# A change to a kernel

A Trainium2 kernel in Tile. Each change is traced through the code before it is run; then its result is given, and at the end why.

## The inputs

From the reference program:

~~~python
D_MODEL = 2048
BATCH = 1
SEQ = 256
DEPTH = 1
D_HEAD = 128
NSA_HEADS = 8
NSA_KV_GROUPS = 2
NSA_Q_PER_KV = NSA_HEADS // NSA_KV_GROUPS
SB_HEADS = 8
MIX_WIDTH = (NSA_HEADS + SB_HEADS) * D_HEAD
NSA_KV_WIDTH = NSA_KV_GROUPS * D_HEAD
IN_WIDTHS = (NSA_HEADS * D_HEAD,) + (NSA_KV_WIDTH,) * 6 + (NSA_HEADS * 3,) + (SB_HEADS * D_HEAD,) * 3
IN_COLS = sum(IN_WIDTHS)
CMP_LEN = 32
CMP_STRIDE = 16
SEL_LEN = 64
SEL_TOPK = 16
WINDOW = 512
Q_BLOCK = 128
T5_BUCKETS = 32
T5_MAX_DIST = 128
N_MEM = 256
MEM_HEADS = 4
MEM_HEAD_DIM = 128
PEER_N_KEYS = 128
PEER_N_EXPERTS = PEER_N_KEYS * PEER_N_KEYS
PEER_HEADS = 8
PEER_TOPK = 16
PEER_D_KEY = 256
PEER_TOK_BLOCK = 128
RMS_EPS = 1e-6
NEG_INF = -1e30
BIG = 1e9
kernel_name = 'hybrid_nsa_stickbreak_peer'
_drawn_inputs = setup_inputs
def setup_inputs(seed: int = 0) -> dict:
    key = jax.random.key(seed)
    ks = jax.random.split(key, 24)
    def nrm(k, shape, scale):
        return jax.random.normal(k, shape, jnp.float32) * scale
    def gain(k, shape):
        return 1.0 + 0.02 * jax.random.normal(k, shape, jnp.float32)
    L = DEPTH
    return {
        'x': nrm(ks[0], (BATCH, SEQ, D_MODEL), 1.0),
        'mem': nrm(ks[1], (BATCH, N_MEM, D_MODEL), 1.0),
        't5_table': nrm(ks[2], (T5_BUCKETS, NSA_HEADS), 0.2),
        'norm_mix': gain(ks[3], (L, D_MODEL)),
        'w_in': nrm(ks[4], (L, D_MODEL, IN_COLS), D_MODEL ** -0.5),
        'cmp_pos_k': nrm(ks[5], (L, CMP_LEN, D_HEAD), 0.02),
        'cmp_w1_k': nrm(ks[6], (L, CMP_LEN * D_HEAD, D_HEAD), (CMP_LEN * D_HEAD) ** -0.5),
        'cmp_w2_k': nrm(ks[7], (L, D_HEAD, D_HEAD), D_HEAD ** -0.5),
        'cmp_pos_v': nrm(ks[8], (L, CMP_LEN, D_HEAD), 0.02),
        'cmp_w1_v': nrm(ks[9], (L, CMP_LEN * D_HEAD, D_HEAD), (CMP_LEN * D_HEAD) ** -0.5),
        'cmp_w2_v': nrm(ks[10], (L, D_HEAD, D_HEAD), D_HEAD ** -0.5),
        'w_out': nrm(ks[11], (L, MIX_WIDTH, D_MODEL), MIX_WIDTH ** -0.5),
        'norm_mem_q': gain(ks[12], (L, D_MODEL)),
        'norm_mem_kv': gain(ks[13], (L, D_MODEL)),
        'w_mem_q': nrm(ks[14], (L, D_MODEL, MEM_HEADS * MEM_HEAD_DIM), D_MODEL ** -0.5),
        'w_mem_k': nrm(ks[15], (L, D_MODEL, MEM_HEADS * MEM_HEAD_DIM), D_MODEL ** -0.5),
        'w_mem_v': nrm(ks[16], (L, D_MODEL, MEM_HEADS * MEM_HEAD_DIM), D_MODEL ** -0.5),
        'w_mem_o': nrm(ks[17], (L, MEM_HEADS * MEM_HEAD_DIM, D_MODEL), (MEM_HEADS * MEM_HEAD_DIM) ** -0.5),
        'norm_ffn': gain(ks[18], (L, D_MODEL)),
        'peer_w_q': nrm(ks[19], (L, D_MODEL, PEER_HEADS * PEER_D_KEY), D_MODEL ** -0.5),
        'peer_sub_keys': nrm(ks[20], (L, PEER_HEADS, 2, PEER_N_KEYS, PEER_D_KEY // 2), (PEER_D_KEY // 2) ** -0.5),
        'peer_u': nrm(ks[21], (L, PEER_N_EXPERTS, D_MODEL), D_MODEL ** -0.5),
        'peer_v': nrm(ks[22], (L, PEER_N_EXPERTS, D_MODEL), (PEER_HEADS * PEER_TOPK) ** -0.5),
        'norm_final': gain(ks[23], (D_MODEL,)),
    }
def setup_inputs(seed=0):
    import zlib
    import numpy as np
    out = dict(_drawn_inputs(seed))
    spreads = {}
    factors = {'norm_mix': 5.058,
     'cmp_pos_k': 8.0,
     'cmp_pos_v': 8.0,
     'norm_mem_q': 8.0,
     'norm_mem_kv': 8.0,
     'norm_ffn': 54.727,
     'norm_final': 8.292}
    for name, (base, spread) in spreads.items():
        noise = np.random.default_rng([zlib.crc32(name.encode()), seed]).standard_normal(out[name].shape)
        drawn = base * np.exp(spread * noise) if base else spread * noise
        out[name] = __import__('jax').numpy.asarray(drawn.astype(out[name].dtype))
    for name, factor in factors.items():
        out[name] = (out[name] * factor).astype(out[name].dtype)
    return out
~~~

## The kernel

This version passes the check below. Parts that the changes do not touch are left out, as marked.

~~~python
import math
from contextlib import ExitStack
import numpy as np
import concourse.bass as bass
import concourse.tile as tile
from concourse import mybir
F32 = mybir.dt.float32
F32R = mybir.dt.float32r
U32 = mybir.dt.uint32
BF16 = mybir.dt.bfloat16
SYNC = mybir.DependencyInfo(mybir.DependencyClass.Sync, mybir.DependencyReason.DATA)
AF = mybir.ActivationFunctionType
ALU = mybir.AluOpType
AX = mybir.AxisListType
T = 256
D = 2048
KD = D // 128
# ... lines 18 to 24 left out
GROUP = 8
# ... lines 26 to 34 left out
class Layer:
# ... lines 36 to 40 left out
        t = self.st.tile([128, 4 * W], F32, tag="raw", name="raw", bufs=RAW)[:, :HALF]
# ... lines 42 to 45 left out
    def parts(self, raw, eng=None):
        nc = self.nc
        hi = self.st.tile([128, HALF], F32R, tag="hi", name="hi", bufs=HI)
        nc.scalar.activation(hi, raw, AF.Copy)
        lo = self.st.tile([128, HALF], F32R, tag="lo", name="lo", bufs=LO)
        self.last_lo = (eng or nc.vector).tensor_tensor(out=lo, in0=raw, in1=hi.bitcast(F32), op=ALU.subtract)
        return hi, lo
    def scaled(self, raw, val):
        nc = self.nc
        hi = self.st.tile([128, HALF], F32R, tag="hi", name="hi", bufs=HI)
        nc.scalar.activation(hi, raw, AF.Copy, scale=val)
        lo = self.st.tile([128, HALF], F32R, tag="lo", name="lo", bufs=LO)
        self.last_lo = nc.vector.scalar_tensor_tensor(lo, raw, val, hi.bitcast(F32), op0=ALU.mult, op1=ALU.subtract)
        return hi, lo
    def fm_mm(self, ps, hi, lo, pair, ks, first, last, m=128):
        mm = self.nc.tensor.matmul
        for n, k in enumerate(ks):
            mm(ps, hi[:, n * m:(n + 1) * m], pair[:, k, :], start=first and n == 0, stop=False)
# ... lines 64 to 75 left out
    def fm_block(self, tiles, pair, engs=(None, None)):
# ... lines 77 to 88 left out
    def join(self, ps, out):
        nc = self.nc
        nc.scalar.activation(out, ps[:, T:], AF.Copy)
        nc.vector.tensor_add(out, out, ps[:, :T])
    def acc(self, shape):
        return self.accp.tile(shape, F32, tag="acc", name="acc", bufs=3)
    def tm_block(self, tiles, pair, hook=None):
# ... lines 96 to 114 left out
    def make_pair(self, pair, k, src, g):
        nc = self.nc
        nc.scalar.activation(pair[:, k, :T], src, AF.Copy, scale=g)
# ... lines 118 to 134 left out
    def square_sum(self, src, ssq, first, pool):
# ... lines 136 to 139 left out
        if first:
# ... lines 141 to 144 left out
    def run(self):
        nc, tc, a = self.nc, self.tc, self.a
        with ExitStack() as top:
            enter = top.enter_context
            self.accs = ExitStack()
            self.accp = self.accs.enter_context(tc.tile_pool(name="accp", bufs=3, space=bass.MemoryType.PSUM))
            self.cst = enter(tc.tile_pool(name="cst", bufs=1))
            self.dram = enter(tc.tile_pool(name="dram", bufs=1, space=bass.MemoryType.DRAM))
            self.st = enter(tc.tile_pool(name="st", bufs=1))
            self.pb = enter(tc.tile_pool(name="pb", bufs=1))
# ... lines 155 to 158 left out
            self.gs = c.tile([128, 4, KD], F32, name="gs")
            self.rstd = c.tile([128, T], F32, name="rstd")
            self.rstd_c = c.tile([128, 2], F32, name="rstd_c")
            nc.gpsimd.dma_start(self.gs, a["gains"])
# ... lines 163 to 165 left out
            self.hres = self.dram.tile([128, KD, T], F32, name="hres")
# ... lines 167 to 172 left out
    def front(self):
        nc, tc, a = self.nc, self.tc, self.a
        with ExitStack() as es:
# ... lines 176 to 185 left out
            def mem_pair(q):
# ... lines 187 to 191 left out
                for k in range(2 * q, 2 * q + 2):
                    self.make_pair(pair, k, memT[:, k, :], self.gs[:, 1, k:k + 1])
# ... lines 194 to 197 left out
            for tb in range(2):
                nc.scalar.activation(vm[:, tb, :], p[tb], AF.Copy)
            xp = self.pb.tile([128, KD, 2 * T], F32R, tag="pairb", name="pair_x")
            ssq_m, ssq = ssq, fp.tile([128, T], F32, tag="half", name="ssq_x", bufs=2)
            xT = fp.tile([128, KD, T], F32, tag="big", name="xT")
            for b in range(4):
                xs = xT[:, b * 4:(b + 1) * 4, :]
                nc.sync.dma_start(xs, a["xT"][:, b * 4:(b + 1) * 4, :])
# ... lines 206 to 209 left out
                for n in range(4):
                    k = b * 4 + n
                    self.make_pair(xp, k, xs[:, n, :], self.gs[:, 0, k:k + 1])
                self.join(p, kmT[:, b, :])
                self.square_sum(xs, ssq, b == 0, fp)
# ... lines 215 to 233 left out
            def clear(n=1, after=None):
                for _ in range(min(n, len(todo))):
                    dst = todo.pop(0)
                    ins = nc.gpsimd.dma_start(dst, zero[:, :dst.shape[2]].unsqueeze(1).to_broadcast(list(dst.shape)))
                    tc.add_manual_dep(ins.ins, (after or self.last_lo).ins.name, SYNC, reason="not ahead of the loads")
# ... lines 239 to 260 left out
            for tb in range(2):
                nc.scalar.activation(vt[:, tb, :], p[tb], AF.Copy, scale=rstd_t[:, tb:tb + 1])
# ... lines 263 to 270 left out
            for cb in range(2):
                p = self.tm_block([a["w_vsb"][cb, q] for q in range(8)], xp)
                for tb in range(2):
                    nc.scalar.activation(v_sb[:, tb, cb * 512:(cb + 1) * 512], p[tb], AF.Copy,
                                         scale=rstd_t[:, tb:tb + 1])
# ... lines 276 to 294 left out
            hp = self.pb.tile([128, KD, 2 * T], F32R, tag="pairb", name="pair_h")
            for b in range(KD):
                p = self.fm_block(a["w_out"][b], op)
                t = fp.tile([128, T], F32, tag="half", name="half", bufs=2)
                nc.scalar.activation(t, p[:, T:], AF.Copy)
# ... lines 300 to 303 left out
                self.make_pair(hp, b, hT[:, b, :], self.gs[:, 2, b:b + 1])
# ... lines 305 to 308 left out
            scale = fp.tile([128, 2], F32, name="scale_q")
            self.rstd_columns(ssq, scale)
            nc.vector.tensor_scalar_mul(scale, scale, SCALE)
            neg = fp.tile([128, 2], F32, name="scale_n")
            nc.vector.tensor_scalar_mul(neg, scale, -1.0)
            om = fp.tile([128, 4, 2 * T], F32R, tag="om", name="pair_om")
            qms = []
            for h in range(4):
# ... lines 317 to 319 left out
                self.mem_head(h, qm, scale, neg, kmT, vm, om)
            ssq = self.rstd
            self.x3 = self.pb.tile([128, KD, 2 * T], F32R, tag="pairb", name="pair_f")
            for b2 in range(8):
                hi, lo = self.split(a["w_mem_o"][b2], nc.gpsimd if b2 % 2 else None)
                for n in range(2):
# ... lines 326 to 329 left out
                    self.make_pair(self.x3, b, hT[:, b, :], self.gs[:, 3, b:b + 1])
            for q in range(4):
                self.square_sum(hT[:, q * 4:(q + 1) * 4, :], ssq, q == 0, fp)
            for q in range(4):
                nc.gpsimd.dma_start(self.hres[:, q * 4:(q + 1) * 4, :], hT[:, q * 4:(q + 1) * 4, :])
# ... lines 335 to 337 left out
        for tb in range(2):
# ... lines 339 to 343 left out
    def bias_table(self):
# ... lines 345 to 358 left out
        for tb in range(2):
# ... lines 360 to 366 left out
        def turned():
            for tb in range(2):
                for h in range(0, 8, 2):
                    p = self.ps.tile([128, 2, T], F32, tag="lg", name="ps_turn", bufs=2)
                    nc.tensor.matmul(p, turn, rev[:, tb, h:h + 2, :], start=True, stop=True)
                    nc.scalar.activation(self.bias[:, tb, h:h + 2, :], p, AF.Copy)
# ... lines 373 to 415 left out
    def gates(self, xp):
# ... lines 417 to 419 left out
        hi = self.st.tile([128, HALF], F32R, tag="hi", name="wgh", bufs=HI)[:, :KD * 24]
        nc.scalar.activation(hi, src, AF.Copy)
# ... lines 422 to 424 left out
        self.fm_mm(p, hi, lo, xp, range(KD), True, True, m=24)
# ... lines 426 to 430 left out
        for tb in range(2):
# ... lines 432 to 449 left out
    def nsa(self, g, tb, qT, kv, vt, gates, op):
# ... lines 451 to 456 left out
        for n, name in enumerate(("k_slc", "k_win")):
# ... lines 458 to 468 left out
            for sb in range(tb + 1):
# ... lines 470 to 474 left out
                nc.scalar.activation(eT, pt, AF.Copy)
# ... lines 476 to 496 left out
        nc.scalar.activation(eT[:N_CMP], pt[:N_CMP], AF.Copy)
# ... lines 498 to 500 left out
    def out_pair(self, op, hs, tq, src):
        nc = self.nc
        hi = op[:, hs, tq]
        nc.scalar.activation(hi, src, AF.Copy)
        return nc.vector.tensor_tensor(out=op[:, hs, T + tq.start:T + tq.stop], in0=src, in1=hi.bitcast(F32),
                                       op=ALU.subtract)
    def stick(self, h, q, k, v_sb, sbm, tri, op):
        nc, fp, ps = self.nc, self.fp, self.ps
        pz = ps.tile([128, 512], F32, tag="lg", name="ps_z", bufs=2)
        nc.tensor.matmul(pz[:, :256], k[:, :128], q, start=True, stop=True)
        nc.tensor.matmul(pz[:, 256:384], k[:, 128:], q[:, 128:], start=True, stop=True)
        w = lambda tag: fp.tile([128, 384], F32, tag=tag, name=tag, bufs=2)
        z = w("z1")
        nc.vector.scalar_tensor_tensor(z, pz[:, :384], SCALE, sbm, op0=ALU.mult, op1=ALU.add)
        u = w("z2")
        nc.scalar.activation(u, z, AF.Abs)
        nc.scalar.activation(u, u, AF.Exp, scale=-1.0)
        nc.scalar.activation(u, u, AF.Ln, bias=1.0)
        sp = u
        nc.vector.scalar_tensor_tensor(sp, z, 0.0, u, op0=ALU.max, op1=ALU.add)
        pc = ps.tile([128, 512], F32, tag="lg", name="ps_c", bufs=2)
        nc.tensor.matmul(pc[:, :384], tri, sp, start=True, stop=False)
        nc.tensor.matmul(pc[:, 128:256], self.ones, sp[:, 256:384], start=False, stop=True)
        nc.vector.tensor_sub(z, z, pc[:, :384])
        nc.scalar.activation(z, z, AF.Exp)
        po = ps.tile([128, 512], F32, tag="po", name="ps_so", bufs=1)
        nc.tensor.matmul(po[:, :256], v_sb[:, 0, h * 128:(h + 1) * 128], z[:, :256], start=True, stop=False)
        nc.tensor.matmul(po[:, 128:256], v_sb[:, 1, h * 128:(h + 1) * 128], z[:, 256:384],
                         start=False, stop=True)
        return self.out_pair(op, 8 + h, slice(0, T), po[:, :256])
    def mem_head(self, h, qm, scale, neg, kmT, vm, om):
        nc, fp, ps = self.nc, self.fp, self.ps
        pl = ps.tile([128, 2, T], F32, tag="lg", name="ps_ml", bufs=2)
        for tb in range(2):
            nc.tensor.matmul(pl[:, tb, :], qm[:, tb * 128:(tb + 1) * 128], kmT[:, h, :], start=True, stop=True)
        m = fp.tile([128, 2], F32, tag="mm", name="mm", bufs=2)
        nc.vector.tensor_reduce(out=m, in_=pl, axis=AX.X, op=ALU.max)
        nc.vector.tensor_mul(m, m, neg)
        e = fp.tile([128, 2, T], F32, tag="l", name="em", bufs=2)
        z = fp.tile([128, 2], F32, tag="mz", name="mz", bufs=2)
        for tb in range(2):
            nc.scalar.activation(e[:, tb, :], pl[:, tb, :], AF.Exp, bias=m[:, tb:tb + 1], scale=scale[:, tb:tb + 1],
                                 accum_out=z[:, tb:tb + 1])
        nc.vector.reciprocal(z, z)
        for tb in range(2):
            nc.vector.tensor_scalar_mul(e[:, tb, :], e[:, tb, :], z[:, tb:tb + 1])
        pt = ps.tile([128, 512], F32, tag="tp", name="ps_mt", bufs=1)
        for mb in range(2):
            for tb in range(2):
                nc.tensor.transpose(pt[:, mb * 256 + tb * 128:mb * 256 + (tb + 1) * 128],
                                    e[:, tb, mb * 128:(mb + 1) * 128], self.ident)
        eT = fp.tile([128, 512], F32, tag="pT", name="eTm", bufs=2)
        nc.scalar.activation(eT, pt, AF.Copy)
        po = ps.tile([128, 512], F32, tag="po", name="ps_mo", bufs=1)
        for mb in range(2):
            nc.tensor.matmul(po[:, :256], vm[:, mb, h * 128:(h + 1) * 128], eT[:, mb * 256:(mb + 1) * 256],
                             start=mb == 0, stop=mb == 1)
        self.out_pair(om, h, slice(0, T), po[:, :256])
    def peer(self):
        nc, tc, a = self.nc, self.tc, self.a
        with ExitStack() as es:
            self.ba = ba = es.enter_context(tc.tile_pool(name="ba", bufs=1, reuse_waits="tile"))
            self.gw = es.enter_context(tc.tile_pool(name="gw", bufs=1, reuse_waits="tile"))
            self.buf = []
            self.total = [ba.tile([128, 128], F32, name="total%d" % tb) for tb in range(2)]
            self.place = [ba.tile([128, 128], U32, name="place%d" % tb) for tb in range(2)]
            token = ba.tile([128, 2], F32, name="token")
            nc.gpsimd.dma_start(token, a["token"])
            self.token = token
            self.listing = False
            puts = self.puts = []
            def some(n):
                for _ in range(n):
                    if puts:
                        puts.pop(0)()
            with ExitStack() as e2:
                ps = self.ps = e2.enter_context(tc.tile_pool(name="ups", bufs=2, reuse_waits="tile", space=bass.MemoryType.PSUM))
                pieces = []
                with tc.tile_pool(name="tk", bufs=1, reuse_waits="tile") as tk:
                    self.tk = tk
                    self.gate = [tk.tile([128, 128], F32, name="gate%d" % tb) for tb in range(2)]
                    self.spot = [tk.tile([128, 128], F32, name="spot%d" % tb) for tb in range(2)]
                    self.vt = [tk.tile([128, T], F32, name=n) for n in ("norm_v", "norm_t")]
                    self.vt2 = [tk.tile([128, 2], F32, name=n) for n in ("norm_v2", "norm_t2")]
                    self.rstd_columns(self.rstd, self.rstd_c, "sc", 2)
                    self.rstd_rows(self.rstd, self.rstd, "sc", 2)
                    i16 = self.i16 = self.iota[:, :16]
# ... lines 588 to 605 stand in the diff
                                self.renew(whole)
                            else:
# ... lines 608 to 620 stand in the diff
                            pieces += self.topk_pieces(h, tb, pq, sk)
                    c = 0
# ... lines 623 to 629 stand in the diff
                self.bb = bb = es.enter_context(tc.tile_pool(name="bb", bufs=1, reuse_waits="tile"))
                for b in range(8):
                    self.hidden_tile(bb)
                cl = self.cl = es.enter_context(tc.tile_pool(name="cl", bufs=1, reuse_waits="tile"))
                self.before = cl.tile([128, 128], BF16, name="before")
                src = self.gw.tile([128, T], F32, tag="a", name="before_f", bufs=2)[:, :128]
                nc.gpsimd.dma_start(src, a["before"])
                nc.vector.tensor_copy(self.before, src)
                self.ones_b = cl.tile([128, 128], BF16, name="ones_b")
                nc.vector.memset(self.ones_b, 1.0)
                self.count = cl.tile([128, 2, 128], F32, name="count")
# ... lines 641 to 647 stand in the diff
                late, steps = [], []
# ... lines 649 to 655 stand in the diff
                        self.table_read(t, g)
                        done.setdefault(c + 1, []).append((g, t))
                    self.u_chunk(c, c >= first)
                    for g, t in done.pop(c, []):
                        d = self.buf[g // GROUP][:, g % GROUP:g % GROUP + 4, :T]
                        nc.vector.tensor_mul(d, d, t)
                        self.counts(g, g + 4)
                    some(4)
                    if c >= first and (c % 4 == 3 or c >= 124):
                        self.counts(c if c >= 124 else c - 3, c + 1)
                    c += 1
                    if part == 0 and c >= PARTS[0][1] and not early and not done:
                        steps, late = self.lists(0, ps, "sc", 2)
                        part = 1
                    if part == 1 and not late and len(self.sets) < 10:
                        ins = self.fetch(len(self.sets))
                        tc.add_manual_dep(ins.ins, self.last_lo.ins.name, SYNC, reason="beside its chunk")
                    if steps:
                        steps.pop(0)()
                    else:
                        for _ in range(4):
                            if late:
                                late.pop(0)()
                assert part == 1 and len(self.sets) == 10 and not late and not puts, (c, late, self.sets)
            self.accs.close()
            self.v_phase()
    def renew(self, whole):
        nc = self.nc
        for q in range(4):
            xs = slice(q * 4, q * 4 + 4)
            src = whole[:, xs, :]
            nc.scalar.activation(self.x3[:, xs, :T], src, AF.Copy)
            nc.vector.tensor_tensor(out=self.x3[:, xs, T:], in0=src, in1=self.x3[:, xs, :T].bitcast(F32),
                                    op=ALU.subtract)
    def hidden_tile(self, pool):
        t = pool.tile([128, GROUP, W], F32, tag="hb", name="hb", bufs=8)
        g = len(self.buf)
        self.nc.sync.dma_start(t[:, :, T:].bitcast(U32), self.a["number"][:, g * GROUP:(g + 1) * GROUP, :])
        self.buf.append(t)
    def table_read(self, dst, i, behind=None):
        n = dst.shape[1]
        ins = self.nc.gpsimd.dma_start(dst, self.by_key[:, i * T:(i + n) * T].rearrange("j (i t) -> j i t", t=T))
        for old in self.spread.values():
            for w in old:
                self.tc.add_manual_dep(ins.ins, w.ins.name, SYNC, reason="gates of the table")
        if behind is not None:
            self.tc.add_manual_dep(ins.ins, behind.ins.name, SYNC, reason="not before its chunk")
    def u_chunk(self, i, gated):
        nc, a = self.nc, self.a
        dst = self.buf[i // GROUP][:, i % GROUP, :T]
        p = self.fm_block(a["U"][i], self.x3)
        t = self.gw.tile([128, T], F32, tag="a", name="ut", bufs=2) if gated else dst
        self.join(p, t)
        nc.scalar.activation(t, t, AF.Gelu_apprx_tanh)
        if gated:
            nc.vector.tensor_mul(dst, dst, t)
    def counts(self, lo, hi):
        b, lo0 = lo // GROUP, lo // GROUP * GROUP
        for i in range(lo, hi, 2):
            n = min(2, hi - i)
            t = self.gw.tile([128, 2, T], BF16, tag="b", name="signs", bufs=2)[:, :n, :]
            self.nc.scalar.activation(t, self.buf[b][:, i - lo0:i - lo0 + n, :T], AF.Sign)
            self.nc.vector.tensor_reduce(out=self.count[:, :, i:i + n],
                                         in_=t.rearrange("p i (b t) -> p b i t", b=2),
                                         axis=AX.X, op=ALU.add, apply_absolute_value=True)
    def lists(self, part, pool, tag, bufs):
        nc, tc, cl = self.nc, self.tc, self.cl
        lo, hi = PARTS[part]
        n = hi - lo
        v = nc.vector
        cap, base = CAPS[part], BASE[part]
        t = lambda tag, k, dt=F32: cl.tile([128, k, n], dt, tag=tag, name=tag)
        c = self.count[:, :, lo:hi]
        both, f, ok = t("both", 1, BF16), t("f", 4, BF16), t("ok", 4)
        where = cl.tile([128, n], U32, tag="where", name="where")
        got = {}
        def flags():
            x = self.gw.tile([128, T], F32, tag="a", name="pairs", bufs=2)[:, :n].unsqueeze(1)
            v.tensor_mul(x[:, 0], c[:, 0], c[:, 1])
            for j in range(2):
                v.scalar_tensor_tensor(ok[:, j], x[:, 0], 0.0, c[:, j], op0=ALU.is_equal, op1=ALU.mult)
            v.tensor_scalar(f[:, 0:2], ok[:, 0:2], 1.0, None, op0=ALU.is_equal)
            v.tensor_scalar(f[:, 2:4], ok[:, 0:2], 2.0, None, op0=ALU.is_ge)
            v.tensor_scalar(both[:, 0], x[:, 0], 0.0, None, op0=ALU.is_gt)
        def totals(src, k):
            p = pool.tile([128, 4, 128], F32, tag=tag, name="ps_tot", bufs=bufs)
            for j in range(k):
                nc.tensor.matmul(p[:n, j, :], src[:, j, :], self.ones_b, start=True, stop=True)
            got["tot"] = tot = cl.tile([128, 4, 128], BF16, tag="tot", name="tot")
            nc.vector.tensor_copy(tot[:n, :k], p[:n, :k])
        def ranks(src, k):
            tot = got["tot"]
            p = got["p"] = pool.tile([128, 4, 128], F32, tag=tag, name="ps_rank", bufs=bufs)
            for j in range(k):
                nc.tensor.matmul(p[:, j, :n], self.before, src[:, j, :], start=True, stop=False)
                nc.tensor.matmul(p[:, j, :n], tot[:n, j, :], self.before[:n, :n], start=False, stop=True)
        def place():
            p = got["p"]
            for j in range(4):
                v.scalar_tensor_tensor(ok[:, j], p[:, j, :n], float(cap[j] * 128), f[:, j], op0=ALU.is_lt, op1=ALU.mult)
            v.tensor_sub(f, f, ok)
            for j in range(4):
                v.scalar_tensor_tensor(ok[:, j], p[:, j, :n], float(base[j] - BIG), ok[:, j], op0=ALU.add, op1=ALU.mult)
            for j in range(4):
                v.tensor_add(both[:, 0], both[:, 0], f[:, j])
        def spots():
            p = got["p"]
            limit = float(cap[ALL] * 128)
            x = self.gw.tile([128, T], F32, tag="a", name="spots", bufs=2)[:, :n].unsqueeze(1)
            v.tensor_scalar(x[:, 0], p[:, 0, :n], limit, ROWS[part] - limit - base[ALL], op0=ALU.is_ge, op1=ALU.mult)
            v.scalar_tensor_tensor(x[:, 0], p[:, 0, :n], float(base[ALL] - BIG), x[:, 0], op0=ALU.add, op1=ALU.add)
            v.tensor_mul(x[:, 0], x[:, 0], both[:, 0])
            for j in range(4):
                v.tensor_add(x[:, 0], x[:, 0], ok[:, j])
            v.tensor_scalar(x[:, 0], x[:, 0], float(BIG), None, op0=ALU.add)
            v.tensor_copy(where, x[:, 0])
            v.tensor_reduce(out=self.over[:, part:part + 1], in_=both[:, 0], axis=AX.X, op=ALU.add)
        steps = [flags, lambda: totals(f, 4), lambda: ranks(f, 4), place, lambda: totals(both, 1),
                 lambda: ranks(both, 1), spots]
        def write(i):
            ins = nc.gpsimd.indirect_dma_start(
                out=self.rows[part], out_offset=bass.IndirectOffsetOnAxis(ap=where[:, i - lo:i - lo + 1], axis=0),
                in_=self.buf[i // GROUP][:, i % GROUP, :], in_offset=None,
                bounds_check=ROWS[part] + n * 128 - 1, oob_is_err=False)
            tc.declare_no_dep(ins.ins, group="rows%d" % part, reason="rows of their own")
            tc.add_to_no_dep_group("rows%d" % part, ins.ins)
            self.written[part].append(ins)
            return ins
        return steps, [(lambda i=i: write(i)) for i in range(lo, hi)]
    def topk_pieces(self, h, tb, pq, sk):
        nc, tk = self.nc, self.tk
        st = {}
        w = lambda shape, tag, dt=F32, bufs=2: tk.tile(shape, dt, tag=tag, name=tag, bufs=bufs)
        def best16(src, n, val, idx):
            nc.vector.max(out=val[:, 0:8], in_=src)
            nc.vector.max_index(out=idx[:, 0:8], in_max=val[:, 0:8], in_values=src)
            rest = w([128, 256], "rest")
            nc.vector.match_replace(out=rest[:, :n], in_to_replace=val[:, 0:8], in_values=src, imm_value=-3.0e38)
            nc.vector.max(out=val[:, 8:16], in_=rest[:, :n])
            nc.vector.max_index(out=idx[:, 8:16], in_max=val[:, 8:16], in_values=rest[:, :n])
# ... lines 796 to 802 stand in the diff
            else:
                nc.scalar.activation(st["s"][:, 0, :], p[:, 0, :], AF.Copy, scale=self.rstd_c[:, tb:tb + 1])
                nc.scalar.activation(st["s"][:, 1, :], p[:, 1, :], AF.Copy)
            st["v"] = w([128, 2, 16], "v")
            st["i"] = w([128, 2, 16], "i", U32)
            for n in range(2):
                best16(st["s"][:, n, :], 128, st["v"][:, n, :], st["i"][:, n, :])
        def pairs():
            v = st["v"]
            cand = w([128, 16, 16], "cand")
            nc.vector.tensor_tensor(out=cand, in0=v[:, 0, :].unsqueeze(2).to_broadcast([128, 16, 16]),
                                    in1=v[:, 1, :].unsqueeze(1).to_broadcast([128, 16, 16]), op=ALU.add)
            st["bs"] = w([128, 16], "bs")
            st["bi"] = w([128, 16], "bi", U32)
            best16(cand.rearrange("p a b -> p (a b)"), 256, st["bs"], st["bi"])
        def gate():
            bs = st["bs"]
            m = w([128, 1], "bm")
            nc.vector.tensor_scalar_mul(m, bs[:, 0:1], -1.0)
            e = self.gate[tb][:, h * 16:(h + 1) * 16]
            z = w([128, 1], "bz")
            nc.scalar.activation(e, bs, AF.Exp, bias=m, accum_out=z)
            nc.vector.reciprocal(z, z)
            nc.vector.tensor_scalar_mul(e, e, z)
            st["f"] = f = w([128, 2, 16], "if")
            nc.vector.tensor_copy(f, st["i"])
            ab = w([128, 2, 16], "ab", U32)
            nc.vector.tensor_scalar(ab[:, 0, :], st["bi"], 4, None, op0=ALU.logical_shift_right)
            nc.vector.tensor_scalar(ab[:, 1, :], st["bi"], 15, None, op0=ALU.bitwise_and)
            st["abf"] = w([128, 2, 16], "abf")
            nc.vector.tensor_copy(st["abf"], ab)
        def ids():
            key = w([128, 2, 16], "key")
            for n in range(2):
                eq = w([128, 16, 16], "eq")
                nc.vector.tensor_tensor(out=eq, in0=st["abf"][:, n, :].unsqueeze(2).to_broadcast([128, 16, 16]),
                                        in1=self.i16.unsqueeze(1).to_broadcast([128, 16, 16]), op=ALU.is_equal)
                nc.vector.tensor_tensor(out=eq, in0=eq, in1=st["f"][:, n, :].unsqueeze(1).to_broadcast([128, 16, 16]),
                                        op=ALU.mult)
                nc.vector.tensor_reduce(out=key[:, n], in_=eq, axis=AX.X, op=ALU.add)
            nc.vector.scalar_tensor_tensor(key[:, 0], key[:, 1], 128.0, key[:, 0], op0=ALU.mult, op1=ALU.add)
            hs = slice(h * 16, (h + 1) * 16)
            nc.vector.tensor_scalar(self.spot[tb][:, hs], key[:, 0], float(T), self.token[:, tb:tb + 1],
                                    op0=ALU.mult, op1=ALU.add)
            nc.vector.tensor_copy(self.place[tb][:, hs], self.spot[tb][:, hs])
        def sums():
            hs = slice(h * 16, (h + 1) * 16)
            n = h * 16
            if h == 0:
                nc.vector.tensor_copy(self.total[tb][:, hs], self.gate[tb][:, hs])
            else:
                d = w([128, 16 * 112], "dup", bufs=1)[:, :16 * n].rearrange("p (a b) -> p a b", b=n)
                nc.vector.tensor_tensor(out=d, in0=self.spot[tb][:, hs].unsqueeze(2).to_broadcast([128, 16, n]),
                                        in1=self.spot[tb][:, :n].unsqueeze(1).to_broadcast([128, 16, n]),
                                        op=ALU.is_equal)
                nc.vector.tensor_tensor(out=d, in0=d, in1=self.gate[tb][:, :n].unsqueeze(1).to_broadcast([128, 16, n]),
                                        op=ALU.mult)
                t = w([128, 16], "dsum")
                nc.vector.tensor_reduce(out=t, in_=d, axis=AX.X, op=ALU.add)
                nc.vector.tensor_add(self.total[tb][:, hs], t, self.gate[tb][:, hs])
            self.puts.extend((lambda s=s: self.put_gate(h, tb, s)) for s in range(h * 16, (h + 1) * 16))
        def first():
            keys()
        def second():
            pairs()
            gate()
        def third():
            ids()
            sums()
        return [first, second, third]
    def put_gate(self, h, tb, s):
        tc = self.tc
        ins = self.nc.gpsimd.indirect_dma_start(
            out=self.table, out_offset=bass.IndirectOffsetOnAxis(ap=self.place[tb][:, s:s + 1], axis=0),
            in_=self.total[tb][:, s:s + 1], in_offset=None, bounds_check=128 * 128 * T - 1, oob_is_err=False)
        tc.declare_no_dep(ins.ins, group="gates", reason="places of their own, or ordered by hand")
        tc.add_to_no_dep_group("gates", ins.ins)
        for w in self.spread.get((h - 1, tb), []):
            tc.add_manual_dep(ins.ins, w.ins.name, SYNC, reason="the same place")
        self.spread.setdefault((h, tb), []).append(ins)
# ... lines 883 to 902 left out
    def after(self, ins, part):
        assert len(self.written[part]) == PARTS[part][1] - PARTS[part][0]
        for w in self.written[part]:
            self.tc.add_manual_dep(ins.ins, w.ins.name, SYNC, reason="rows of the lists")
# ... lines 907 to 909 left out
    def fetch(self, i):
        nc = self.nc
        part, cls, k = self.seq[i]
        if (part, cls) not in self.index:
            t = self.cl.tile([128, CAPS[part][cls]], U32, name="index%d%d" % (part, cls))
            ins = nc.gpsimd.dma_start(t.unsqueeze(2), self.listed(part, cls)[:, :, T:T + 1].bitcast(U32))
            self.after(ins, part)
            self.index[part, cls] = t
        raw = self.homes[i].tile([128, GROUP * W], F32, tag="hb", name="vrows", bufs=8)[:, :D]
        ins = nc.gpsimd.indirect_dma_start(
# ... lines 920 to 923 left out
        return ins
    def v_phase(self):
        nc, tc, a = self.nc, self.tc, self.a
        fin = self.pb.tile([128, 4, D], F32, tag="pairb", name="fin")
# ... lines 928 to 931 left out
        with ExitStack() as es:
# ... lines 933 to 939 left out
            def products(tb, hf, passes, last=False):
                first = not started[tb][hf]
                for n, (h, v) in enumerate(passes):
                    for q in range(2):
                        mm(out[tb][hf * 2 + q], h, v[:, q * 512:(q + 1) * 512], start=first and n == 0,
# ... lines 945 to 948 left out
            def hidden_pair(src, into=None):
                n = src.shape[-1]
                hh, hl = (t[:, :n] for t in into or pair())
                nc.scalar.activation(hh, src, AF.Copy)
                nc.vector.tensor_tensor(out=hl, in0=src, in1=hh.bitcast(F32), op=ALU.subtract)
                return hh, hl
            def begin(first, n):
                t = self.st.tile([128, 4 * W], F32, tag="raw", name="listed", bufs=RAW)
                units = []
                for j in range(n):
                    part, cls, k = self.seq[first + j]
                    listed = t[:, j * W:(j + 1) * W]
                    ins = nc.sync.dma_start(listed, self.listed(part, cls)[:, k, :])
                    self.after(ins, part)
                    raw = self.sets.pop(first + j)
# ... lines 964 to 990 left out
            def run(upto, beside=[], steps=[], split=None):
                while at[0] < self.ends[upto]:
                    first, n = self.bundles[at[0]]
                    while ahead[0] < min(len(self.seq), first + (12 if first < 40 else 16)):
                        if self.seq[ahead[0]][0] == 1:
                            while beside:
                                beside.pop(0)()
                        self.fetch(ahead[0])
                        ahead[0] += 1
                    units = opened.pop(at[0], None) or begin(first, n)
                    for hf in range(2):
                        if hf and at[0] + 1 < self.ends[upto]:
                            opened[at[0] + 1] = begin(*self.bundles[at[0] + 1])
                        for unit in units:
# ... lines 1005 to 1010 left out
                            elif beside:
                                ins = beside.pop(0)()
                                tc.add_manual_dep(ins.ins, self.last_lo.ins.name, SYNC, reason="beside a block")
                    at[0] += 1
            bank(0)
            nc.gpsimd.dma_start(res, self.hres)
# ... lines 1017 to 1059 left out
            def finish(tb, y):
                for q in (3, 0, 1, 2):
                    cs = slice(q * 512, (q + 1) * 512)
                    if q == 3:
                        nc.scalar.activation(og[tb][:, cs], og[tb][:, cs], AF.Copy, scale=y)
# ... lines 1065 to 1078 left out
    def rest(self, hidden_pair, products, into):
        nc, tc, a, cl = self.nc, self.tc, self.a, self.cl
        V2 = a["V"].rearrange("e (n d) -> (e n) d", n=2)
        t, raw = (self.st.tile([128, 4 * W], F32, tag="raw", name="rest_raw", bufs=RAW) for _ in range(2))
        raw = raw[:, :HALF]
        highs = self.st.tile([128, HALF], F32R, tag="hi", name="rest_hi", bufs=HI)
        lows = self.st.tile([128, HALF], F32R, tag="lo", name="rest_lo", bufs=LO)
        count = nc.values_load(self.flag[0:1, 0:1], min_val=0, max_val=16384)
        with tc.If(count > 0):
            order = raw[:, :128]
            for part, (lo, hi) in enumerate(PARTS):
# ... lines 1090 to 1097 left out
                for j in range(n):
                    nc.vector.memset(t[:, :W], 0.0)
                    ins = nc.gpsimd.indirect_dma_start(
# ... lines 1101 to 1106 left out
                    for hf in range(2):
# ... lines 1108 to 1115 left out
                        nc.scalar.activation(highs, raw, AF.Copy)
# ... lines 1117 to 1196 left out
~~~

## The check

Each version is built for the chip and then run in the instruction-level simulator with its race detector on. The run must end, and the outputs must be finite and agree with the reference within bounds. A version can fail by a data race, a semaphore race, a deadlock, NaN or inf, wrong values, a read of memory that it has not written, or a refusal by the build. The simulator fills memory that was never written with NaN and refuses most reads of bytes that still belong to an earlier tile. Tile gives a tile its slot at its first write; tiles of one tag take their slots in the order in which the code first writes them, while other ready work may be reordered; a deadlock over slots is found when the kernel is built.

## Change 1, to the kernel above

~~~diff
--- before.py
+++ after.py
@@ -588,18 +588,17 @@
                     whole = tk.tile([128, KD, T], F32, name="whole")
                     for q in range(4):
                         xs = slice(q * 4, q * 4 + 4)
-                        x32 = self.x3[:, xs, :].bitcast(F32)
-                        nc.gpsimd.tensor_add(whole[:, xs, :], x32[:, :, :T], x32[:, :, T:])
+                        nc.gpsimd.dma_start(whole[:, xs, :], self.hres[:, xs, :])
                     normed = 0
                     for h in range(8):
-                        sk = tk.tile([128, 2, 128], F32, tag="sk", name="sk", bufs=2)
+                        sk = tk.tile([128, 2, 128], F32, tag="sk", name="sk", bufs=8)
                         nc.sync.dma_start(sk, a["subkeys"][:, 2 * h:2 * h + 2, :])
                         if 2 <= h < 6:
                             for _ in range(2):
                                 self.hidden_tile(ba)
                         pq = []
                         for p2 in range(2):
-                            q = tk.tile([128, T], F32, tag="q", name="q", bufs=4)
+                            q = tk.tile([128, T], F32, tag="q", name="q", bufs=16)
                             if (h, p2) == (7, 1):
                                 p = self.whole_block(a["w_pq"][2 * h + p2], whole)
                                 nc.scalar.activation(q, p, AF.Copy)
@@ -608,13 +607,17 @@
                                 p = self.fm_block(a["w_pq"][2 * h + p2], self.x3)
                                 self.join(p, q)
                             pq.append(q)
+                            if 2 * h + p2 in (5, 7, 9, 11):
+                                for k in range(4 * h - 8 + 2 * p2 - 2, 4 * h - 8 + 2 * p2 + 2):
+                                    nc.scalar.activation(whole[:, k, :], whole[:, k, :], AF.Copy,
+                                                         scale=self.gs[:, 3, k:k + 1])
                             if 2 * h + p2 in (7, 9, 11, 13):
                                 xs = slice(normed, normed + 4)
                                 nc.vector.tensor_tensor(out=whole[:, xs, :], in0=whole[:, xs, :],
                                                         in1=self.rstd.unsqueeze(1).to_broadcast([128, 4, T]),
                                                         op=ALU.mult)
                                 normed += 4
-                            elif 2 * h + p2 in (2, 4, 5, 6, 8, 10):
+                            elif 2 * h + p2 in (4, 6, 8):
                                 pieces.pop(0)()
                             some(4)
                         for tb in range(2):
@@ -623,7 +626,7 @@
                     while pieces:
                         self.u_chunk(c, False)
                         c += 1
-                        if c > 1:
+                        if c > 1 and c % 5:
                             pieces.pop(0)()
                         some(4)
                     assert c <= 8 * GROUP, c
@@ -641,7 +644,7 @@
                 self.over = cl.tile([128, 2], F32, name="over")
                 self.plan()
                 end = c + (len(puts) + 3) // 4
-                first = (end + 20 + GROUP - 1) // GROUP * GROUP
+                first = (end + 16 + GROUP - 1) // GROUP * GROUP
                 early = list(range(0, first, 4))
                 done = {}
                 part = 0
@@ -649,7 +652,7 @@
                 while c < 128:
                     if c % GROUP == 3 and c + 5 >= first and c + 5 < 128:
                         self.table_read(self.buf[(c + 5) // GROUP][:, :, :T], c + 5, self.last_lo)
-                    if c >= end + 9 and early:
+                    if c >= end + 5 and early:
                         g = early.pop(0)
                         t = self.st.tile([128, 4 * W], F32, tag="raw", name="gates", bufs=RAW)
                         t = t[:, :4 * T].rearrange("p (i t) -> p i t", t=T)
@@ -796,7 +799,8 @@
         def keys():
             p = self.ps.tile([128, 2, 128], F32, tag="sc", name="ps_s")
             for n in range(2):
-                nc.tensor.matmul(p[:, n, :], pq[n][:, tb * 128:(tb + 1) * 128], sk[:, n, :], start=True, stop=True)
+                ins = nc.tensor.matmul(p[:, n, :], pq[n][:, tb * 128:(tb + 1) * 128], sk[:, n, :], start=True, stop=True)
+                self.tc.add_manual_dep(ins.ins, self.last_lo.ins.name, SYNC, reason="beside its block")
             st["s"] = w([128, 2, 128], "s")
             if h < 7:
                 nc.scalar.activation(st["s"], p, AF.Copy, scale=self.rstd_c[:, tb:tb + 1])
~~~

### Trace

1. The diff, in order.
 a. `whole[:, xs, :]` is filled by four gpsimd DMAs from DRAM tile `hres`, no longer by adding the halves of `x3`.
 b. Tag `sk` goes from 2 to 8 slots, tag `q` from 4 to 16.
 c. After blocks 5, 7, 9 and 11, ScalarE multiplies four rows of `whole` in place by `self.gs[:, 3, k:k + 1]`.
 d. Early piece pops move from blocks (2, 4, 5, 6, 8, 10) to (4, 6, 8).
 e. The chunk loop skips a pop where `c % 5` is 0.
 f. `end + 20` becomes `end + 16`, and `end + 9` becomes `end + 5`.
 g. Each `keys` matmul gains a SYNC edge to `self.last_lo`.

2. What `whole` holds. `x3` was made by `self.make_pair(self.x3, b, hT[:, b, :], self.gs[:, 3, b:b + 1])`, so the old sum was hT times gain. `hres` gets `hT[:, q * 4:(q + 1) * 4, :]` in the same layout [128, KD, T]. The new fill is therefore hT without its gain, and the gain must reach every row exactly once before use.

3. The gain ranges, from `range(4 * h - 8 + 2 * p2 - 2, 4 * h - 8 + 2 * p2 + 2)`. Block 5 is h=2, p2=1, giving 0..3. Block 7 gives 4..7, block 9 gives 8..11 and block 11 gives 12..15. All 16 rows are hit once. The rstd multiply at 7, 9, 11, 13 takes `normed` 0, 4, 8, 12, one step behind the gain each time. `whole_block` at (7, 1), block 15, and `renew` after it see the finished product. Both multiplies are elementwise, and values keep full fp32 where the sum of two rounded halves stood before.

4. Legality and ordering of those accesses. ScalarE reads and writes SBUF fp32, with a [128,1] scale in SBUF, in place over the same [128, T] slice. The DMA goes DRAM to SBUF with no cast. Could it read `hres` too soon? The Trainium skill says two DMAs on one queue are not ordered, so a completion wait is required. Both ends are accesses to a tracked tile (`self.dram.tile`), written through ordinary slices and in no no-dep group, so the wait is generated. `hres` is written in `front` before `peer`, and `res` in `v_phase` only reads it. `whole` may lie over the old `hT`, whose reads by the `hres` stores must end first; tile releases carry that, and those stores need nothing of `whole`.

5. Space. `sk` grows 6 KiB and `q` 12 KiB, so `tk` is added up in bytes per partition. Gates and spots are 2048, norms 2048 and whole 16384, making 20480. sk adds 8192 and q 16384, making 45056. s and rest add 4096, v and i 512, and cand 2048, making 51712. bs and bi add 256, if/ab/abf/key 1024, and eq 2048, making 55040. dup adds 7168, dsum 128, and the [128,1] and [128,2] tiles about 32, making 62368. Can that exceed the space? `tk` closes before `bb` opens on the same base, with `ba` and `gw` open in both phases. `bb` holds eight tiles of GROUP*W fp32. The W definition is left out, but column T exists in a row (`T:T + 1`), so W is at least 257 and `bb` at least 8*8*257*4 = 65792. That exceeds 62368 by 3424, and `cl` adds `before`, `ones_b`, `count`, `ok`, `f`, `tot` and more on top. Padding of a few small tiles stays in the hundreds of bytes. The peak within `peer` was and remains the `bb` phase.

6. The pops. `topk_pieces` gives 3 pieces for 16 (h, tb), 48 in all. At block 4, 12 pieces are present, so the early pops never meet an empty list. They run first, second, third of (0, 0), leaving 45. In the loop the number popped after count c is c - 1 - floor(c/5). At c=56 it is 44 and at c=57 it is 45. So c ends at 57, within `assert c <= 8 * GROUP`, and the last chunk 56 uses `buf[7]`, the eighth `ba` tile. Pieces remain in list order, so the two-slot tags rotate as each (h, tb) ends.

7. The puts. Each third piece adds 16, and each `some(4)` removes 4. Block 8 adds 16, gone by block 11. In the loop the thirds fall at c = 4, 8, 12, 16, 19, 23, 27, 31, 34, 38, 42, 46, 49, 53, 57. A gap of four drains 16 for 16, and each of the three gaps of three leaves 4 more. The backlog after `some(4)` is 12 at c=4, 16 at 19, 20 at 34 and 24 at 49, and still 24 at 57. So `end` = 57 + 6 = 63.

8. The constants after it. `first` = ceil((63+16)/8)*8 = 80, and early reads begin at 63+5 = 68. The passing code had 42 pops in the loop and c=43; its backlog was 12 at c=4 and grew by 4 over 13 gaps to 64, so `end` was 59, `first` ceil(79/8)*8 = 80 and early reads also began at 68. Both agree. Puts are all traced by c=63, and `table_read` adds an edge to every entry of `self.spread`. The first direct read is at c=75 for rows 80..87, `buf[10]`. Early g runs 0..76 at c=68..87, multiplied one trip later, long after chunk g+3. From c=68 on the list and fetch trips are those of the passing code, so the final assert meets the same counts, whatever PARTS is.

9. The new edge in `keys`. Can it close a cycle? `last_lo` is the subtract of a block already traced, and its slot needs only earlier matmuls. The question is slots: with an edge to a late block, `keys` can no longer move ahead to free `q` and `sk`. For q in block 4, four slots would need the `keys` of both tb of h=0, and (0, 1) now waits for a chunk-loop block. That block follows on TensorE and needs acc slots whose `join` wants a `q` slot, which would be a circle. The 16 q tiles equal 8*2 and the 8 sk tiles equal h=0..7, so no `q` or `sk` ever waits for a release. That suspicion ends at `bufs=16` and `bufs=8`.

10. Other slots around `keys`. PSUM tag `sc` has two buffers; each tile is read by the copies in the same piece, and blocks accumulate in the separate `acc` pool. `hb` in `ba` has eight slots, one for each of the eight hidden tiles made there. `bb` tiles wait on `tk` tiles whose accessors are traced earlier. `fm_block`'s body is left out, but its lo producer is recorded in `parts` or `scaled`. The matmul's returned object must have `.ins`; no printed line uses that of a matmul, which leaves some risk.

11. `x3` loses a reader, the old add. Its other readers include the block matmuls and `renew`, which also overwrites it through tracked slices. No wait was tied to the add by hand. The table window shrinks by four chunks, but `table_read` waits on real completions, so the distance affects only time.

12. Weighing. The riskiest new access is the `hres` load into `whole` with its delayed gain. It closes by the tracked DRAM tile and by the range 0..15 being covered before the rstd multiply. The next riskiest is the `keys` edge, closed by the full slot counts. Space holds by 3424 bytes before `cl` is counted. The forecast is a pass, the remainder lying with left-out lines and the matmul handle.

Verdict before the run: it passes the check (chance of passing: 85 in 100).

### Result

The version passed the check.

## Why change 1 passed

A near version deadlocked:

~~~text
DeadlockException: Deadlock detected!
Tile fin_14368 (needed by I-14377, InstDMACopy from kernel.py::1021) is waiting for a slot of tag 'pairb' of pool 'pb' (bufs=1); all of that tag's slots are held by pair_f_4574.
Tile sk_5150 (needed by I-5151, InstDMACopy from kernel.py::595) is waiting for a slot of tag 'sk' (without tag= or offset=, a tile's tag is its name) of pool 'tk' (bufs=2); all of that tag's slots are held by sk_4954, sk_5052.
Tile q_5156 (needed by I-5202, InstActivation from kernel.py::91) is waiting for a slot of tag 'q' (without tag= or offset=, a tile's tag is its name) of pool 'tk' (bufs=4); all of that tag's slots are held by q_4956, q_5004, q_5054, q_5102.
[cut]
~~~

From that version to this one:

~~~diff
--- before.py
+++ after.py
@@ -592,5 +592,5 @@
                     normed = 0
                     for h in range(8):
-                        sk = tk.tile([128, 2, 128], F32, tag="sk", name="sk", bufs=2)
+                        sk = tk.tile([128, 2, 128], F32, tag="sk", name="sk", bufs=8)
                         nc.sync.dma_start(sk, a["subkeys"][:, 2 * h:2 * h + 2, :])
                         if 2 <= h < 6:
@@ -599,5 +599,5 @@
                         pq = []
                         for p2 in range(2):
-                            q = tk.tile([128, T], F32, tag="q", name="q", bufs=4)
+                            q = tk.tile([128, T], F32, tag="q", name="q", bufs=16)
                             if (h, p2) == (7, 1):
                                 p = self.whole_block(a["w_pq"][2 * h + p2], whole)
~~~

The easiest place to break is the edge in `keys`: `self.tc.add_manual_dep(ins.ins, self.last_lo.ins.name, SYNC, reason="beside its block")`. It holds each score matmul until the most recently traced low-half subtract. Only three pieces are popped among the query blocks, all of (0, 0). The `keys` of (0, 1) is therefore first traced at c=2 in the chunk loop, and waits for a chunk's subtract.

With `bufs=4`, block 4 needs the fifth `q`. A slot frees only after both `keys` of h=0. Block 4's `join` cannot run, its accumulator stays held, and with three `acc` buffers the later blocks, chunks included, stop. That chunk's subtract is what (0, 1) waits for.

The message fits: `q_5156`, needed by `I-5202`, waits while four `q` tiles hold the tag. `sk_5150` is the third key tile against two slots. Its DMA is on the sync queue. `fin_14368` waits behind `pair_f_4574`, likely as a consequence.

Here `bufs=16` equals 8 heads times 2, and `bufs=8` equals 8 heads, so neither tag waits for a release. The deciding rule comes from the message and the check's text: a first write needs a free slot, and a cycle over slots is refused at build.

On a chip. No chip run of this version is shown, and a pass in the simulator leaves that open.

The trace in hindsight. The forecast was right. Step 9 decided it: it found the circle through block 4, (0, 1), the accumulators and `q`, and closed it with 16 and 8 slots. Recounted: 45 loop pops end at c=57, backlog 24, `end` 63, `first` 80, early reads from 68; the earlier code gives 43, 64, 59, 80, 68. The `tk` sum is 62368 bytes, against at least 65792 for `bb`. Step 10 rested partly on the left-out `fm_block` and on the matmul's return having `.ins`; the pass settles the handle, since the build used it. It also settles that space suffices, which step 5 argued from a lower bound on W.

To carry over. When a manual dependency ties a tile's last reader to work traced much later, count how many tiles of that tag are first written before that work, and check that `bufs` covers them or that a slot is released without it.
